# A change to a kernel

A Trainium2 kernel in raw Bass. Each change is traced through the code before it is run; then its result is given, and at the end why.

## The inputs

From the reference program:

~~~python
D_MODEL = 2048
BATCH = 1
SEQ = 256
DEPTH = 1
MLA_HEADS = 8
MLA_Q_RANK = 768
MLA_KV_RANK = 512
MLA_NOPE = 128
MLA_ROPE = 64
MLA_V = 128
ROPE_THETA = 10000.0
Q_BLOCK = 128
NSA_HEADS = 8
NSA_GROUPS = 2
NSA_HPG = NSA_HEADS // NSA_GROUPS
NSA_DK = 192
NSA_DV = 128
CMP_LEN = 32
CMP_STRIDE = 16
CMP_HIDDEN = 256
SLC_LEN = 64
SLC_TOPN = 16
WINDOW = 512
N_BRANCH = 3
NSA_Q_BLOCK = 64
REL_BUCKETS = 32
REL_MAX_DIST = 128
D_FF = 5632
EPS = 1e-6
MIX_WIDTH = MLA_HEADS * MLA_V + NSA_HEADS * NSA_DV
IN_SPLITS = (
    MLA_Q_RANK,
    MLA_KV_RANK,
    MLA_ROPE,
    NSA_HEADS * NSA_DK,
    N_BRANCH * NSA_GROUPS * NSA_DK,
    N_BRANCH * NSA_GROUPS * NSA_DV,
    NSA_HEADS * N_BRANCH,
)
D_IN = sum(IN_SPLITS)
kernel_name = 'hybrid_mla_nsa_macaron_adaln'
_drawn_inputs = setup_inputs
def setup_inputs(seed: int = 0) -> dict:
    key = jax.random.key(seed)
    keys = iter(jax.random.split(key, 40))
    L, D = DEPTH, D_MODEL
    def nrm(shape, s=1.0):
        return jax.random.normal(next(keys), shape, jnp.float32) * s
    def w(shape, fan_in, s=1.0):
        return nrm(shape, s * fan_in ** -0.5)
    def gain(shape):
        return 1.0 + nrm(shape, 0.02)
    return {
        'x': nrm((BATCH, SEQ, D)),
        'c': nrm((BATCH, D)),
        'w_ada': w((L, D, 9 * D), D, 0.5),
        'b_ada': nrm((L, 9 * D), 0.02),
        'norm_ffn1': gain((L, D)),
        'w1_gate': w((L, D, D_FF), D),
        'w1_up': w((L, D, D_FF), D),
        'w1_down': w((L, D_FF, D), D_FF),
        'norm_mix': gain((L, D)),
        'w_in': w((L, D, D_IN), D),
        'mla_q_norm': gain((L, MLA_Q_RANK)),
        'w_uq': w((L, MLA_Q_RANK, MLA_HEADS * (MLA_NOPE + MLA_ROPE)), MLA_Q_RANK),
        'mla_kv_norm': gain((L, MLA_KV_RANK)),
        'w_ukv': w((L, MLA_KV_RANK, MLA_HEADS * (MLA_NOPE + MLA_V)), MLA_KV_RANK),
        'pe_cmp_k': nrm((L, CMP_LEN, NSA_DK), 0.1),
        'w_cmp_k1': w((L, CMP_LEN * NSA_DK, CMP_HIDDEN), CMP_LEN * NSA_DK),
        'w_cmp_k2': w((L, CMP_HIDDEN, NSA_DK), CMP_HIDDEN),
        'pe_cmp_v': nrm((L, CMP_LEN, NSA_DV), 0.1),
        'w_cmp_v1': w((L, CMP_LEN * NSA_DV, CMP_HIDDEN), CMP_LEN * NSA_DV),
        'w_cmp_v2': w((L, CMP_HIDDEN, NSA_DV), CMP_HIDDEN),
        'rel_bias': nrm((REL_BUCKETS, NSA_HEADS), 0.1),
        'w_out': w((L, MIX_WIDTH, D), MIX_WIDTH),
        'norm_ffn2': gain((L, D)),
        'w2_gate': w((L, D, D_FF), D),
        'w2_up': w((L, D, D_FF), D),
        'w2_down': w((L, D_FF, D), D_FF),
        'norm_final': gain((D,)),
    }
def setup_inputs(seed=0):
    import zlib
    import numpy as np
    out = dict(_drawn_inputs(seed))
    spreads = {}
    factors = {'b_ada': 3.779,
     'norm_ffn1': 8.0,
     'norm_mix': 8.0,
     'mla_q_norm': 8.0,
     'mla_kv_norm': 8.0,
     'pe_cmp_k': 8.0,
     'w_cmp_k1': 3.644,
     'w_cmp_k2': 3.633,
     'pe_cmp_v': 40.092,
     'rel_bias': 24.502,
     'norm_ffn2': 23.001,
     'norm_final': 8.504}
    for name, (base, spread) in spreads.items():
        noise = np.random.default_rng([zlib.crc32(name.encode()), seed]).standard_normal(out[name].shape)
        drawn = base * np.exp(spread * noise) if base else spread * noise
        out[name] = __import__('jax').numpy.asarray(drawn.astype(out[name].dtype))
    for name, factor in factors.items():
        out[name] = (out[name] * factor).astype(out[name].dtype)
    return out
~~~

## The kernel

This version passes the check below. Parts that the changes do not touch are left out, as marked.

~~~python
from contextlib import ExitStack
import numpy as np
import concourse.bass as bass
from concourse import mybir
P = 128
F32 = mybir.dt.float32
F32R = mybir.dt.float32r
ALU = mybir.AluOpType
ACT = mybir.ActivationFunctionType
AX = mybir.AxisListType
D, SEQ, FF = 2048, 256, 5632
TT = SEQ // P
KD = D // P
KF = FF // P
CW = 512
Q_RANK, KV_RANK, ROPE, NOPE, VD = 768, 512, 64, 128, 128
HEADS = 8
DK = NOPE + ROPE
# ... lines 19 to 28 left out
C_NK = C_NQ + HEADS * DK
# ... lines 30 to 41 left out
REDO = 2
# ... lines 43 to 67 left out
    if stage in ("uq", "ukv"):
# ... lines 69 to 78 left out
    for stage, (units, panels) in STAGES.items():
# ... lines 80 to 89 left out
def count_chunks():
# ... lines 91 to 96 left out
    for stage, u, accs in where:
# ... lines 98 to 100 left out
    before, steps, uses, last, step = {}, {}, [0, 0], [None, None], 0
    for (stage, u), chunks in of.items():
# ... lines 103 to 116 left out
class Unit:
    def __init__(self, stage, first, i=None, step=1, times=1):
        self.stage, self.first, self.i, self.step, self.times = stage, first, i, step, times
    def at(self, f):
        v = [f(self.first + r * self.step) for r in range(self.times)]
        if self.i is None or self.times == 1:
            return v[0]
        by = v[1] - v[0]
        assert all(b - a == by for a, b in zip(v, v[1:])), (self.stage, v)
        return self.i * by + v[0]
    def column(self):
        return self.at(lambda u: (WIN_ORDER[u] if self.stage == "win" else u) * CW)
    def done(self, j):
        return self.at(lambda u: PANELS[self.stage, u, j][0] + 1)
    def slot(self, j):
        return PANELS[self.stage, self.first, j][3]
    def landed(self, j):
        return self.at(lambda u: 16 * PANELS[self.stage, u, j][1])
    def slot_free(self, j):
        if PANELS[self.stage, self.first, j][2] is None:
            return None
        return self.at(lambda u: PANELS[self.stage, u, j][2] + 1)
def units(eng, stage, first, last, step=1):
# ... lines 140 to 144 left out
def before(U):
    return Unit(U.stage, U.first - 1, U.i, U.step, U.times)
# ... lines 147 to 168 left out
def decoder_layer(nc, x, c, w_ada, b_ada, norm_ffn1, w1_gate, w1_up, w1_down, norm_mix, w_in,
# ... lines 170 to 186 left out
    with ExitStack() as ctx:
        def sb(name, shape, dt=F32, within=ctx):
            return within.enter_context(nc.sbuf_tensor(name, shape, dt))
        def sem(name):
            return ctx.enter_context(nc.semaphore(name))
        ident = sb("ident", [P, P])
# ... lines 193 to 205 left out
        norm_tmp = sb("norm_tmp", [P, 2, CW])
# ... lines 207 to 212 left out
        with ExitStack() as s:
            act_sg = sb("silu_gate", [P, TT, CW], within=s)
# ... lines 215 to 235 left out
        with ExitStack() as s:
            act_hi = sb("actT_hi", [P, KF, SEQ], F32R, within=s)
            act_lo = sb("actT_lo", [P, KF, SEQ], F32R, within=s)
# ... lines 239 to 279 left out
        cmp_p = norm_tmp
# ... lines 281 to 299 left out
        ps = ctx.enter_context(nc.psum_tensor("ps", [P, 8, CW], F32))
        T_BANK, ADA_BANK, MISC_BANK = 4, 6, 7
        raw_landed = [sem(f"raw_landed{s}") for s in range(RING)]
        hi_done, lo_done, mm_done = sem("hi_done"), sem("lo_done"), sem("mm_done")
        ada_landed = [sem(f"ada_landed{s}") for s in range(RING)]
        b_landed = [sem(f"b_landed{s}") for s in range(2)]
        acc_step = sem("acc_step")
        acc_turned, mod_done = sem("acc_turned"), sem("mod_done")
        const_landed, x_landed, rel_landed = sem("const_landed"), sem("x_landed"), sem("rel_landed")
        rel_set, rel_rep_set = sem("rel_set"), sem("rel_rep_set")
        ones_set, rows_set = sem("ones_set"), sem("rows_set")
# ... lines 311 to 318 stand in the diff
        nrm["final"] = {m: sem(f"{m}_final") for m in to_rstd[0:3]}
        gat = {n: sem(n) for n in ("gate_turned", "row_done", "row_stored", "gate_landed")}
        res = {n: {m: sem(f"{m}_{n}") for m in ("bank_read", "x_added")} for n in ("dn0", "wout", "dn1")}
        copied = {n: sem(f"copied_{n}") for n in ("win", "uq", "ukv")}
        A = {n: sem(n) for n in ("bias_landed", "kr_turned", "kr_copied",
# ... lines 324 to 328 left out
                                 "cmp_taken", "cmp_ready", "cmp_exped",
                                 "cmp_turned", "cmp_copied", "cmp_pv", "cmp_o", "cmp_w_landed",
                                 "rope_landed", "pads_set", "cmp_pads_set", "pick_set")}
        final_done_act = sem("final_done_act")
# ... lines 333 to 338 stand in the diff
        ROW_BANK = (MISC_BANK, T_BANK + 1)
        LAST_CW, SKEW = D // CW - 1, 3
        ACT_PIECES = [(1, 1), (1, 2)]
        FINAL_PIECES = [(0, 0), (0, 1), (0, 2), (0, 3), (1, 3), (1, 0)]
        KEY_BANK = (T_BANK, 2, T_BANK)
        SHIFT_OF = {"ffn1": 0, "mix": 3, "ffn2": 6}
        RSTD_USE = {"ffn1": 1, "mix": 2, "ffn2": 4}
        half_tmp, half_hi, half_lo = sem("half_tmp"), sem("half_hi"), sem("half_lo")
        def t_bank(n, r):
            return (T_BANK, T_BANK + 1, T_BANK + 2, 2)[r % 4] if n == "mix" else T_BANK + r % NBANKS[n]
# ... lines 349 to 352 left out
        rstd_mm, rstd_b_done = sem("rstd_mm"), sem("rstd_b_done")
# ... lines 354 to 356 left out
        cw_landed = [sem(f"cw_landed{s}") for s in range(CMP_RING)]
        K_BANK, V_BANK, HID_BANK = 7, 3, 7
        half_used = sem("half_used")
        half_landed = [sem(f"half_landed{s}") for s in range(HALF_RING)]
        redo_step, redo_mm, redo_sum = sem("redo_step"), sem("redo_mm"), sem("redo_sum")
# ... lines 362 to 367 stand in the diff
            return 2 * (q - START_CHUNKS) + p // RING + 1 + min(q - START_CHUNKS, 4)
        def redo_panel(u, j):
            e, n = j - 3 * RING, u - REDO
            return (e, n, n % 2 * RING + e) if e >= 0 and 0 <= n < 4 else None
        tile_done = sem("tile_done")
        TILE_BASE, n_units = {}, 0
        for stage in ("dn0", "win", "wout", "dn1"):
# ... lines 375 to 377 left out
        def bank_of(U):
            return 2 * (U.first % 2) if U.stage in ("dn0", "wout", "dn1") else 0
# ... lines 380 to 388 left out
        def _(sp):
            def load(U, j, src, width=CW):
# ... lines 391 to 394 left out
                sp.dma_start(dst, src).then_inc(raw_landed[U.slot(j)], 16)
            def columns(w, k, U, width=CW):
                return w[:, k:k + 2, bass.ds(U.column(), width)]
            def load_ada(U, e, p):
                col = U.at(lambda u: ada_column(ADA_OF[U.stage, u][e][0]))
                q0, a = ADA_OF[U.stage, U.first][e]
                if p == 0:
# ... lines 402 to 405 left out
                    sp.dma_start(b_row[0:1, a, :], b_ada[0:1, bass.ds(col * CW, CW)]).then_inc(b_landed[a], 16)
                if U.stage == "gu0" and p < RING and REDO < U.first <= REDO + 4:
                    sp.wait_ge(redo_step, 8 * (U.first - REDO - 1) + 2 * p + 2)
                if U.stage == "gu0":
# ... lines 410 to 412 left out
                sp.dma_start(ada_raw[:, p % RING, :].rearrange("p (k n) -> p k n", k=2),
                             w_ada_t[:, 2 * p:2 * p + 2, bass.ds(col * CW, CW)]).then_inc(ada_landed[p % RING], 16)
            def store_gate(f):
                sp.wait_ge(gat["row_done"], f + 1)
                sp.dma_start(gate_scratch.ap()[f].rearrange("(k p) -> k p", p=P), gate_row[:, :])\
                    .then_inc(gat["row_stored"], 16)
# ... lines 419 to 424 stand in the diff
                    if U.stage in ("dn0", "dn1") and U.first == 0:
                        f = 0 if U.stage == "dn0" else 2
                        if j == 14:
                            store_gate(f)
# ... lines 429 to 434 stand in the diff
                    panel(U, j)
                    if U.stage == "gu0" and redo_panel(U.first, j) is not None:
                        e, n, p = redo_panel(U.first, j)
                        sp.wait_ge(acc_step, ada_steps(U, 0, 2 * (RING + e) + 2))
# ... lines 439 to 462 left out
            for i in range(START_CHUNKS):
                for j in range(4):
                    gate_up(0)(Unit("gu0", i // 4), i % 4 * 4 + j)
# ... lines 466 to 468 left out
            for u in range(REDO, REDO + 5):
                load_unit(Unit("gu0", u), gate_up(0))
            for U in units(sp, "gu0", REDO + 5, STAGES["gu0"][0]):
                load_unit(U, gate_up(0))
            load_unit(Unit("dn0", 0), rows_of(down_w[0]))
            for U in units(sp, "dn0", 1, STAGES["dn0"][0]):
# ... lines 475 to 478 left out
            sp.wait_ge(mm_done, Unit("dn0", D // CW - 1).done(KF // 2 - 1))
# ... lines 480 to 483 left out
            for p in range(CMP_FIRST, STAGES["win"][0]):
                U = Unit("win", p)
                for j in range(STAGES["win"][1]):
# ... lines 487 to 489 left out
                    for m in cmp_load_after((p - CMP_FIRST) * STAGES["win"][1] + j):
# ... lines 491 to 493 left out
                        for rows, src, first in (((slice(0, P), k1[0:P], 0),),
                                                 ((slice(0, ROPE), k1[P:DK], 0), (slice(ROPE, P), k1[P:DK], CMP_LEN // 2)),
                                                 ((slice(0, P), v1, 0),))[which]:
                            sp.dma_start(cw_ring[rows, slot * 2 * CW:(slot + 1) * 2 * CW].rearrange("p (l n) -> p l n", l=4),
                                         src[:, first + l0:first + l0 + 4, :]).then_inc(cw_landed[slot], 16)
# ... lines 499 to 543 left out
        def _(pool):
# ... lines 545 to 567 left out
            pool.wait_ge(mm_done, Unit("dn0", D // CW - 1).done(KF // 2 - 1))
# ... lines 569 to 599 left out
        def _(pe):
# ... lines 601 to 642 left out
            def turn_norm(n, r, src):
# ... lines 644 to 652 left out
                for kk in range(2):
                    for t in range(TT):
                        dst = ps[:, t_bank(n, r), (kk * TT + t) * P:(kk * TT + t + 1) * P]
                        mm = pe.transpose(dst, src(2 * r % KD + kk, t), ident[:, :])
# ... lines 657 to 701 left out
                            more(j)
                        elif j == RING - 2:
                            spread_tile(n, 1)
            def rounds_ahead(n, r, src=x_tile):
# ... lines 706 to 719 stand in the diff
            def turn_redone():
                pe.wait_ge(redo_sum, 3 * TT)
                pe.wait_ge(gu[0]["actT_lo_done"], 2 * order(0, REDO + 4))
                for b in range(2):
                    for kk in range(2):
                        for t in range(TT):
                            mm = pe.transpose(ps[:, T_BANK + b, (kk * TT + t) * P:(kk * TT + t + 1) * P],
# ... lines 727 to 733 stand in the diff
                def more(j):
                    if j == 0:
                        turn_norm("ffn2", BY_TILE["ffn2"], x_tile)
                if fresh:
                    first_panels("ffn2", U, 2, lambda j: 2 * (j % 2), ready, more)
                for j in range(RING if fresh else 0, KD):
                    if fresh:
# ... lines 741 to 744 left out
                    elif j == 0:
                        pe.wait_ge(gu[f]["silu_done"], U.at(lambda u: 2 * order(f, u)))
                    elif j == 1:
                        pe.wait_ge(gu[f]["prod_done"], U.at(lambda u: 2 * order(f, u)))
# ... lines 749 to 756 stand in the diff
                        turn_redone()
            def turn_gate(f):
                pe.wait_ge(mod_done, GATE_CHUNKS[f])
                c0 = GATE_SEG[f] * KD
                pe.transpose(ps[0:KD, MISC_BANK, 0:P], mod_cols[:, c0:c0 + KD], ident[:, :]).then_inc(gat["gate_turned"], 1)
            def down_unit(f, U):
# ... lines 763 to 765 left out
                for j in range(L - skewed):
                    if j == L - 2 and U.first == 0:
                        pe.wait_ge(gu[f]["actT_lo_done"], 2 * order(f, FF // CW))
                        if f == 0:
                            pe.wait_ge(redo_sum, 4 * TT)
                    def tile_ready(t):
                        if j == 0 and U.first > 1:
                            pe.wait_ge(done, U.at(lambda u: 2 * (u - 2) + t + 1))
                        elif j == 0 and U.first == 1:
                            pe.wait_ge(gu[f]["prod_done"], 2 * order(f, FF // CW))
                        elif j == 0:
                            pe.wait_ge(gu[f]["silu_done"], 2 * order(f, FF // CW))
# ... lines 778 to 785 stand in the diff
                        turn_gate(2 * f)
                if skewed and f == 0:
                    last_panels(U, (act_hi, act_lo), lambda j: turn_ada(U, 1) if j == 20 else None)
                elif skewed:
                    last_panels(U, (act_hi, act_lo))
            pe.wait_ge(const_landed, 16 * 10)
            pe.transpose(ps[:, MISC_BANK, 0:NV], v_rows[:, :], ident[0:NV, 0:NV]).then_inc(v_turned, 1)
            def turn_start(q):
                turn_ada(Unit("start", q), 0)
            def first_panel(i, e):
# ... lines 796 to 801 left out
                panel(Unit("gu0", u), j, (hT_hi, hT_lo), j // 2 * 2, 2 * (j % 2), j < 2, j >= KD - 2)
# ... lines 803 to 813 left out
            spread_rstd("ffn1", T_BANK)
# ... lines 815 to 833 left out
            def first_rounds(n, src, added=None):
                if n in BY_TILE:
                    spread_tile(n, 0)
                for r in range(NBANKS[n]):
# ... lines 838 to 841 left out
                    if n == "mix" and r == 3:
                        pe.wait_ge(res["dn0"]["bank_read"], 2 * LAST_CW + 1)
                    turn_norm(n, r, src)
            for u in range(REDO, REDO + 5):
                gate_up_unit(0, Unit("gu0", u), False)
            for U in units(pe, "gu0", REDO + 5, FF // CW):
                gate_up_unit(0, U, False)
            down_unit(0, Unit("dn0", 0))
            for u in range(1, D // CW):
                down_unit(0, Unit("dn0", u))
            def project_in(U, width=CW):
                L = STAGES["win"][1]
                def ready(j, t):
                    if j == 0:
                        pe.wait_ge(res["dn0"]["bank_read"], 2 * LAST_CW)
# ... lines 857 to 914 left out
            def turn_keys(r):
                k0 = C_NK + 2 * r * DK
                pe.wait_ge(copied["win"], win_copied((k0, k0 + 2 * DK)))
                for i in range(2):
                    for t in range(TT):
                        k0 = C_NK + (2 * r + i) * DK
# ... lines 921 to 1140 left out
            gate_up_unit(1, Unit("gu1", 0), True)
            for a, b in ((1, 5), (5, FF // CW)):
                for U in units(pe, "gu1", a, b):
                    gate_up_unit(1, U, False)
            down_unit(1, Unit("dn1", 0))
            for u in range(1, D // CW):
                down_unit(1, Unit("dn1", u))
        @block.scalar
        def _(act):
            def hi(U, j):
# ... lines 1151 to 1154 left out
                    act.wait_ge(mm_done, free)
                act.activation(part(U, w_hi, s), part(U, raw, s), ACT.Copy).then_inc(hi_done, 1)
            def silu(f, U):
                act.wait_ge(mm_done, U.done(KD - 2))
# ... lines 1159 to 1169 stand in the diff
                act.wait_ge(nrm[n]["mean"], 1)
                act.activation(stat[:, 2, 0:w], stat[:, 1, 0:w], ACT.Sqrt).then_inc(nrm[n]["root"], 1)
            def x_squares(n, added, U):
                c0 = U.at(lambda u: u * CW)
                for t in range(TT):
                    if added is not None:
                        act.wait_ge(added, U.at(lambda u: 2 * u + t + 1))
                    act.activation(norm_tmp[:, t, :], x_sb[:, t, bass.ds(c0, CW)], ACT.Square,
                                   accum_out=x_sq[:, t, bass.ds(U.at(lambda u: u), 1)]).then_inc(nrm[n]["squares"], 1)
                act.wait_ge(nrm[n]["squares"], U.at(lambda u: 2 * u + 2))
            def last_squares(n, added, t):
                c0 = LAST_CW * CW
                act.wait_ge(added, 2 * LAST_CW + t + 1)
                act.activation(act_sg[:, t, :], x_sb[:, t, c0:c0 + CW], ACT.Square,
# ... lines 1184 to 1188 left out
            def copy_rstd_tile(n, t):
                act.wait_ge(rstd_mm, RSTD_USE[n] + t)
                act.activation(rstd_b[:, t * P:(t + 1) * P], ps[:, MISC_BANK, t * P:(t + 1) * P], ACT.Copy)\
                   .then_inc(rstd_b_done, 1)
            def hi_half(n, t, r):
                act.wait_ge(half_tmp, half_count(n, t, r))
                for kk in range(2):
                    k, at = 2 * r + kk, kk * SEQ + t * P
                    ins = act.activation(hT_hi[:, k, t * P:(t + 1) * P], norm_tmp[:, r % 2, at:at + P], ACT.Identity,
                                         bias=shift_col(n, k))
                ins.then_inc(half_hi, 1)
            def first_hi(r):
                act.wait_ge(nrm["ffn1"]["tmp_done"], r + 1)
                k, src = 2 * r % KD, norm_tmp[:, r % 2, :]
                if 2 * r < KD:
                    ins = act.activation(hT_hi[:, k:k + 2, :].rearrange("p k n -> p (k n)"), src, ACT.Copy)
                else:
                    act.wait_ge(mod_done, r // 2 + 1)
                    act.wait_ge(mm_done, Unit("gu0", 0).done(k + 1))
                    for kk in range(2):
                        ins = act.activation(hT_hi[:, k + kk, :], src[:, kk * SEQ:(kk + 1) * SEQ], ACT.Identity,
                                             bias=shift_col("ffn1", k + kk))
                ins.then_inc(nrm["ffn1"]["T_hi_done"], 1)
            def spill(b):
                act.wait_ge(mm_done, Unit("gu0", 0).done(KD - 2 + b // 2))
                for t in range(TT):
                    act.activation(unshifted[:, b + t, :], ps[:, b + t, :], ACT.Copy).then_inc(spilled, 1)
# ... lines 1216 to 1219 left out
            def redo_hi():
                for b in range(2):
                    act.wait_ge(redo_turned, b + 1)
                    act.activation(act_hi[:, 2 * b:2 * b + 2, :].rearrange("p k n -> p (k n)"), ps[:, T_BANK + b, :], ACT.Copy)\
                       .then_inc(redo_act, 1)
            def round_hi(n, r, T, k):
                if n == "o":
                    act.wait_ge(nrm[n]["turned"], r + 1)
                    src = ps[:, T_BANK + r % NBANKS[n], :]
                else:
                    act.wait_ge(nrm[n]["tmp_done"], rounds(n, r))
                    src = norm_tmp[:, r % 2, :]
                if n in ("mix", "ffn2"):
                    for kk in range(2):
                        ins = act.activation(T[:, k + kk, :], src[:, kk * SEQ:(kk + 1) * SEQ], ACT.Identity,
                                             bias=shift_col(n, k + kk))
                else:
                    ins = act.activation(T[:, k:k + 2, :].rearrange("p k n -> p (k n)"), src, ACT.Copy)
                ins.then_inc(nrm[n]["T_hi_done"], 1)
            def copy_rstd(n, bank):
                act.wait_ge(rstd_mm, RSTD_USE[n])
                act.activation(rstd_b[:, :], ps[:, bank, 0:SEQ], ACT.Copy).then_inc(rstd_b_done, 1)
            def copy_gate(f):
# ... lines 1243 to 1245 left out
                act.activation(gate_row[:, :], ps[0:KD, MISC_BANK, 0:P], ACT.Copy, scale=GATE_FACTOR[f])\
                   .then_inc(gat["row_done"], 1)
            def copy_out(stage, U, dst, bank, width=CW):
                at = U.column()
                for t in range(TT):
                    wait_products(act, U, t)
                    act.activation(dst[:, t, bass.ds(at, width)], ps[:, bank + t, 0:width], ACT.Copy)\
                       .then_inc(copied[stage], 1)
            dma = act.dma_start
            dma(ident[:, :], ident_c).then_inc(const_landed, 16)
# ... lines 1256 to 1287 left out
                    hi(U, j)
                    if j % per == 0:
                        round_hi(n, j // per, hT_hi, j // per * 2)
            def gate_up_unit(f, U):
                for j in range(KD):
# ... lines 1293 to 1299 stand in the diff
                    if f == 0 and (U.first, j) == (REDO + 4, 10):
                        redo_hi()
            def down_unit(f, U):
                for j in range(STAGES[U.stage][1]):
                    hi(U, j)
# ... lines 1305 to 1311 stand in the diff
                    elif j == 3:
                        x_squares(("mix", "final")[f], res[U.stage]["x_added"], before(U))
            def copy_bias_rows(first, last):
                for h in range(first, last):
                    act.wait_ge(rev_mm, h + 1)
                    act.activation(rev_b[:, h, :], ps[:, bias_bank(h), 0:384], ACT.Copy, scale=1.0 / SCALE).then_inc(rev_done, 1)
# ... lines 1318 to 1321 left out
            for u in range(D // CW):
                x_squares("ffn1", None, Unit("dn0", u))
            root("ffn1", TT)
            def start_hi(i, e):
                hi(Unit("gu0", i // 4), i % 4 * 4 + e)
            start_hi(0, 0)
            copy_bias_rows(4, 6)
            copy_rstd("ffn1", T_BANK)
# ... lines 1330 to 1346 left out
            for u in range(REDO, REDO + 2):
                gate_up_unit(0, Unit("gu0", u))
            act.wait_ge(rev_done, HEADS + 1)
            dma(bias_scratch.ap(), rev_b[:, :, :]).then_inc(rev_stored, 16)
            for u in range(REDO + 2, REDO + 5):
                gate_up_unit(0, Unit("gu0", u))
            for U in units(act, "gu0", REDO + 5, FF // CW):
                gate_up_unit(0, U)
            down_unit(0, Unit("dn0", 0))
            for U in units(act, "dn0", 1, D // CW):
                down_unit(0, U)
            def copy_keys(r):
                act.wait_ge(A["k_turned"], r + 1)
                act.activation(key_pair(kT128, r),
                               ps[:, T_BANK, :].rearrange("p (k n) -> p k n", k=2), ACT.Copy).then_inc(A["kT_copied"], 1)
# ... lines 1362 to 1368 left out
            def copy_hidden(i):
                act.wait_ge(A["cw_used"], (CMP_FROM[2], CMP_PANELS)[i])
                act.activation(hid[:, i, :], ps[:, (K_BANK, V_BANK)[i], 0:CMP_HID], ACT.Copy).then_inc(A["hid_done"], 1)
# ... lines 1372 to 1415 left out
            def copy_q(u):
# ... lines 1417 to 1423 left out
                act.activation(qkT[:, e % 2, :], ps[:, T_BANK, :], ACT.Copy).then_inc(A["qk_copied"], 1)
# ... lines 1425 to 1430 left out
            def copy_p(u):
# ... lines 1432 to 1434 left out
                act.activation(probsT[:, u % 2, :], ps[:, 6 + u % 2, 0:3 * P], ACT.Copy).then_inc(A["pT_copied"], 1)
# ... lines 1436 to 1445 left out
            act.activation(krT[ROPE:P, :], ps[ROPE:P, T_BANK + 1, 0:SEQ], ACT.Copy).then_inc(A["kr_copied"], 1)
# ... lines 1447 to 1449 left out
            for s in range(last + 3):
# ... lines 1451 to 1459 left out
                if s == last:
                    for t in range(TT):
                        act.wait_ge(A["cmp_turned"], t + 1)
                        act.activation(cmp_pT[:, t, :], ps[:, T_BANK + t, 0:SEQ], ACT.Copy).then_inc(A["cmp_copied"], 1)
# ... lines 1464 to 1488 left out
            for t, piece in ACT_PIECES:
                sl = slice(piece * CW, (piece + 1) * CW)
                act.activation(x_sb[:, t, sl], x_sb[:, t, sl], ACT.Copy, scale=stat[:, 5, t:t + 1]).then_inc(final_done_act, 1)
        @block.vector
        def _(dve):
# ... lines 1494 to 1566 left out
            def norm_tile(n, t):
                r, e = root_of_tile(n, t)
                dve.tensor_scalar(diag_r[:, t, :], ident[:, :], r, e, ALU.mult, ALU.mult).then_inc(nrm[n]["xn_done"], 1)
            def norm_x(n):
                x_rstd(n)
                for t in range(TT):
                    ins = dve.tensor_scalar(diag_r[:, t, :], ident[:, :], stat[:, 5, t:t + 1], None, ALU.mult)
# ... lines 1574 to 1579 left out
            def round_tmp(n, r):
# ... lines 1581 to 1587 left out
                for kk in range(2):
                    k = 2 * r + kk
                    dst, src = (a[:, kk * SEQ:(kk + 1) * SEQ]
                                for a in (norm_tmp[:, r % 2, :], ps[:, t_bank(n, r), :]))
                    if n == "mla":
                        ins = dve.tensor_scalar(dst, src, v_cols[:, VROWS["q"] + k:VROWS["q"] + k + 1], None, ALU.mult)
                    else:
                        ins = dve.scalar_tensor_tensor(dst, src, scale_cols[:, k:k + 1], rstd_b[:, :], ALU.mult, ALU.mult)
                ins.then_inc(nrm[n]["tmp_done"], 1)
            def round_half(n, t, r):
# ... lines 1598 to 1602 left out
                for kk in range(2):
                    k, at = 2 * r + kk, kk * SEQ + t * P
                    ins = dve.scalar_tensor_tensor(norm_tmp[:, r % 2, at:at + P], ps[:, t_bank(n, r), at:at + P],
                                                   scale_cols[:, k:k + 1], rstd_b[:, t * P:(t + 1) * P], ALU.mult, ALU.mult)
                ins.then_inc(half_tmp, 1)
            def lo_half(n, t, r):
                dve.wait_ge(half_hi, half_count(n, t, r))
                for kk in range(2):
                    k, at = 2 * r + kk, kk * SEQ + t * P
                    ins = dve.scalar_tensor_tensor(hT_lo[:, k, t * P:(t + 1) * P], norm_tmp[:, r % 2, at:at + P],
# ... lines 1613 to 1615 left out
            def round_lo(n, r):
                dve.wait_ge(nrm[n]["T_hi_done"], rounds(n, r))
                for kk in range(2):
                    k = 2 * r + kk
                    ins = dve.scalar_tensor_tensor(hT_lo[:, k, :], norm_tmp[:, r % 2, kk * SEQ:(kk + 1) * SEQ],
                                                   shift_col(n, k), hT_hi[:, k, :].bitcast(F32), ALU.add, ALU.subtract)
                ins.then_inc(nrm[n]["T_lo_done"], 1)
            def o_lo(r):
                dve.wait_ge(nrm["o"]["T_hi_done"], r + 1)
                dve.tensor_tensor(hT_lo[:, 2 * r:2 * r + 2, :].rearrange("p k n -> p (k n)"),
                                  ps[:, T_BANK + r % NBANKS["o"], :],
                                  hT_hi[:, 2 * r:2 * r + 2, :].rearrange("p k n -> p (k n)").bitcast(F32), ALU.subtract)\
                   .then_inc(nrm["o"]["T_lo_done"], 1)
            def product(f, U):
                dve.wait_ge(mm_done, U.done(KD - 1))
                for t in range(TT):
# ... lines 1632 to 1643 stand in the diff
                s = res[U.stage]
                dve.wait_ge(gat["gate_landed"], 16 * (("dn0", "wout", "dn1").index(U.stage) + 1))
                at = U.at(lambda u: u * CW)
                for t in tiles:
                    wait_products(dve, U, t)
                    dve.tensor_tensor(act_sg[:, t, :], ps[:, bank_of(U) + t, :], gate[:, bass.ds(at, CW)], ALU.mult)\
                       .then_inc(s["bank_read"], 1)
                    dve.wait_ge(s["bank_read"], U.at(lambda u: 2 * u + t + 1))
                    xs = x_sb[:, t, bass.ds(at, CW)]
                    dve.tensor_tensor(xs, xs, act_sg[:, t, :], ALU.add).then_inc(s["x_added"], 1)
# ... lines 1654 to 1668 left out
            def first_tmp(r):
# ... lines 1670 to 1674 left out
                for kk in range(2):
                    k, cols = 2 * r % KD + kk, slice(kk * SEQ, (kk + 1) * SEQ)
                    ins = dve.scalar_tensor_tensor(norm_tmp[:, r % 2, cols], ps[:, T_BANK, cols], scale_cols[:, k:k + 1],
                                                   rstd_b[:, :], ALU.mult, ALU.mult)
                ins.then_inc(nrm["ffn1"]["tmp_done"], 1)
            def first_low(r):
                dve.wait_ge(nrm["ffn1"]["T_hi_done"], r + 1)
                k, src = 2 * r % KD, norm_tmp[:, r % 2, :]
                if 2 * r < KD:
                    ins = dve.tensor_tensor(hT_lo[:, k:k + 2, :].rearrange("p k n -> p (k n)"), src,
                                            hT_hi[:, k:k + 2, :].rearrange("p k n -> p (k n)").bitcast(F32), ALU.subtract)
                else:
                    for kk in range(2):
                        ins = dve.scalar_tensor_tensor(hT_lo[:, k + kk, :], src[:, kk * SEQ:(kk + 1) * SEQ],
# ... lines 1689 to 1691 left out
            def start_lo(i, e):
                lo(Unit("gu0", i // 4), i % 4 * 4 + e)
# ... lines 1694 to 1720 left out
            def redo_add(u, j):
# ... lines 1722 to 1724 left out
                for kk in range(2):
                    k, step = 2 * p + kk, 8 * n + 2 * e + kk
                    src = ada_raw[:, e, kk * CW:(kk + 1) * CW]
# ... lines 1728 to 1733 left out
                    else:
                        ins = dve.scalar_tensor_tensor(acc[:, 1, :], src, shift_col("ffn1", k), acc[:, 1, :],
# ... lines 1736 to 1749 left out
            def redo_low():
                for b in range(2):
                    dve.wait_ge(redo_act, TT + b + 1)
                    dve.tensor_tensor(act_lo[:, 2 * b:2 * b + 2, :].rearrange("p k n -> p (k n)"), ps[:, T_BANK + b, :],
                                      act_hi[:, 2 * b:2 * b + 2, :].rearrange("p k n -> p (k n)").bitcast(F32), ALU.subtract)\
                       .then_inc(redo_sum, 1)
            def fresh_unit(U, n, scale, mods, per, prev, gate):
                make_scale(n, scale, mods)
                lo(U, 0)
                residual(prev, gate, (0,))
                norm_tile(n, 0)
                residual(prev, gate, (1,))
# ... lines 1762 to 1787 left out
            def ada_between(U, j):
# ... lines 1789 to 1793 left out
                if U.stage in ("gu0", "gu1") and j == KD - 1:
                    sum_ada(U, 0)
                if U.stage == "dn0" and j in (17, 21):
                    sum_ada(U, int(j == 21))
            def gate_up_unit(f, U):
                for j in range(KD):
# ... lines 1800 to 1806 stand in the diff
                        redo_add(U.first, j)
                    if f == 0 and j == 4 and U.first in (REDO + 2, REDO + 4):
                        redo_shift(U.first // 2 - REDO)
                    if f == 0 and (U.first, j) == (REDO + 4, 6):
                        redo_product()
                    if f == 0 and (U.first, j) == (REDO + 4, 11):
# ... lines 1813 to 1819 left out
            def down_unit(f, U):
                L = STAGES[U.stage][1]
                for j in range(L):
                    lo(U, j)
                    if j == 1:
                        if U.first == 0:
# ... lines 1826 to 1832 stand in the diff
                        scale_by_final()
                    if (U.stage, U.first, j) == ("dn0", LAST_CW, 8):
                        early_mean("mix")
                    ada_between(U, j)
            for u in range(REDO, REDO + 4):
                gate_up_unit(0, Unit("gu0", u))
            dve.wait_ge(rev_stored, 16)
            gate_up_unit(0, Unit("gu0", REDO + 4))
            for U in units(dve, "gu0", REDO + 5, FF // CW):
                gate_up_unit(0, U)
            down_unit(0, Unit("dn0", 0))
            for u in range(1, D // CW):
                down_unit(0, Unit("dn0", u))
            fresh_unit(Unit("win", 0), "mix", 4, 20, 1, Unit("dn0", LAST_CW), gate_b)
            def copy_rope_keys(r):
                dve.wait_ge(A["k_turned"], r + 1)
                dve.tensor_copy(key_pair(kT64, r)[0:ROPE],
                                ps[0:ROPE, T_BANK + 1, :].rearrange("p (k n) -> p k n", k=2))\
                   .then_inc(A["kT64_copied"], 1)
            def copy_positions():
# ... lines 1853 to 1856 left out
                dve.tensor_reduce(pick[:, :], ident[:, :].rearrange("p (l n) -> p n l", n=32), AX.X, ALU.add)\
                   .then_inc(A["pick_set"], 1)
            def add_position(i, rows, dst, src):
                for g in range(GROUPS):
                    for a in range(2):
                        ls = slice(16 * a, 16 * a + 16)
                        blocks = src(g)[:, 16 * a:16 * a + 16 * N_CMP].rearrange("p (n b) -> p b n", b=16)
# ... lines 1864 to 1867 left out
            dve.tensor_reduce(pick[:, :], ident[:, :].rearrange("p (l n) -> p n l", n=32), AX.X, ALU.add)\
# ... lines 1869 to 1877 left out
            for p in range(1, STAGES["win"][0]):
                U = Unit("win", p)
                for j in range(8):
                    lo(U, j)
                    ada_between(U, j)
                    if j == 3 and p in (2, 3, 4):
                        sum_ada(before(U), 0)
# ... lines 1885 to 1942 left out
            def copy_qr(u):
                if u >= NSA:
# ... lines 1945 to 1947 left out
                    dve.tensor_copy(qrT[:, e % 2, :], ps[:, T_BANK + 1, 0:SEQ]).then_inc(A["qr_copied"], 1)
# ... lines 1949 to 1966 left out
            def outputs(u):
# ... lines 1968 to 1975 left out
                for t in range(TT):
                    dst, src = o[:, t, h * VD:(h + 1) * VD], ps[:, u % 2, t * P:(t + 1) * P]
# ... lines 1978 to 2065 left out
            def last_residual(t):
                U, cols = Unit("dn1", LAST_CW), slice(LAST_CW * CW, D)
                wait_products(dve, U, t)
                then_wait(dve.tensor_tensor(act_sg[:, t, :], ps[:, bank_of(U) + t, :], gate_b[:, cols], ALU.mult))
                dve.tensor_tensor(x_sb[:, t, cols], x_sb[:, t, cols], act_sg[:, t, :], ALU.add)\
                   .then_inc(res["dn1"]["x_added"], 1)
# ... lines 2072 to 2115 left out
~~~

## The check

Each version is built for the chip and then run in the instruction-level simulator with its race detector on. The run must end, and the outputs must be finite and agree with the reference within bounds. A version can fail by a data race, a semaphore race, a deadlock, NaN or inf, wrong values, a read of memory that it has not written, or a refusal by the build. The simulator fills memory that was never written with NaN and refuses most reads of bytes that still belong to an earlier tile.

## Change 1, to the kernel above

~~~diff
--- before.py
+++ after.py
@@ -311,8 +311,8 @@
         v_turned, v_done, silu_c_done = sem("v_turned"), sem("v_done"), sem("silu_c_done")
         rev_mm, rev_done, rev_stored = sem("rev_mm"), sem("rev_done"), sem("rev_stored")
         dve_step, pool_step = sem("dve_step"), sem("pool_step")
-        gu = [{n: sem(f"{n}{f}") for n in ("silu_done", "prod_done", "prod_turned", "actT_hi_done",
-                                          "actT_lo_done")} for f in range(2)]
+        gu = [{n: sem(f"{n}{f}") for n in ("silu_done", "prod_done", "actT_hi_done", "actT_lo_done")} for f in range(2)]
+        prod_blocked, prod_landed = sem("prod_blocked"), sem("prod_landed")
         to_rstd, to_T = ("squares", "mean", "root", "xn_done", "tmp_done"), ("turned", "T_hi_done", "T_lo_done")
         nrm = {n: {m: sem(f"{m}_{n}") for m in to_rstd + to_T} for n in ("ffn1", "mix", "ffn2", "mla")}
         nrm["o"] = {m: sem(f"{m}_o") for m in to_T}
@@ -333,6 +333,7 @@
         final_rstd_done = sem("final_rstd_done")
         final_done, final_b_landed, stored = sem("final_done"), sem("final_b_landed"), sem("stored")
         NORM_OF = {"gu0": "ffn1", "win": "mix", "gu1": "ffn2", "wout": "o"}
+        SP_TURNED, ACT_TURNED, LOW_TURNED, BLOCK_DMAS = 8, 11, 12, 32
         ada_after = {"gu0": 4, "dn0": 4, "win": 0, "gu1": 4}
         NBANKS = {"ffn1": 1, "mix": 4, "ffn2": 2, "mla": 2, "o": 3}
         BY_TILE, HALF_BASE = {"mix": 4, "ffn2": 2}, {"mix": 0, "ffn2": 2 * 4}
@@ -362,6 +363,8 @@
         spilled, redo_act, redo_turned = sem("spilled"), sem("redo_act"), sem("redo_turned")
         def order(f, u):
             return u - (f == 0)
+        def turned_before(f, u):
+            return f * (FF // CW - 1) + order(f, u)
         def bias_bank(h):
             return T_BANK + 1 if h == HEADS else h % 4
         def ada_use(q, p):
@@ -419,6 +422,16 @@
             def load_gate(f, dst):
                 sp.wait_ge(gat["row_stored"], 16 * (f + 1))
                 sp.dma_start(dst, gate_scratch.ap()[f:f + 1, :].broadcast_to([P, D])).then_inc(gat["gate_landed"], 16)
+            def turn_blocks(f, U):
+                sp.wait_ge(prod_blocked, U.at(lambda u: 2 * turned_before(f, u) + 2))
+                k0 = U.at(lambda u: 4 * u)
+                for g in range(4):
+                    for b in range(4):
+                        src = norm_tmp[32 * g:32 * g + 32, :, :].rearrange("i t (k b r) -> i t k b r", k=4, b=4)[:, :, :, b, :]
+                        for t in range(TT):
+                            at = t * P + 32 * g
+                            sp.dma_start(act_lo[32 * b:32 * b + 32, bass.ds(k0, 4), at:at + 32].bitcast(F32), src[:, t])\
+                              .then_inc(prod_landed, 16)
             def load_unit(U, panel):
                 chunks = ADA_OF.get((U.stage, U.first), [])
                 for j in range(STAGES[U.stage][1]):
@@ -429,6 +442,10 @@
                         if j == 18:
                             sp.wait_ge(mm_done, Unit(("gu0", "gu1")[f // 2], FF // CW - 1).done(KD - 1))
                             load_gate(f, gate_b[:, :])
+                    if j == SP_TURNED and U.stage in ("gu0", "gu1") and U.first > 0:
+                        turn_blocks(int(U.stage[2]), before(U))
+                    if j == SP_TURNED and U.stage in ("dn0", "dn1") and U.first == 0:
+                        turn_blocks(int(U.stage[2]), Unit("gu" + U.stage[2], FF // CW - 1))
                     p = j - ada_after.get(U.stage, 0)
                     if 0 <= p < 8 * len(chunks):
                         load_ada(U, p // 8, p % 8)
@@ -706,14 +723,6 @@
                 ahead = r + NBANKS[n] - 1
                 if r >= 1 and ahead < KD // 2:
                     turn_norm(n, ahead, src)
-            def turn_products(f, U):
-                pe.wait_ge(gu[f]["prod_done"], U.at(lambda u: 2 * order(f, u) + 2))
-                for b in range(2):
-                    for kk in range(2):
-                        for t in range(TT):
-                            mm = pe.transpose(ps[:, T_BANK + b, (kk * TT + t) * P:(kk * TT + t + 1) * P],
-                                              act_sg[:, t, (2 * b + kk) * P:(2 * b + kk + 1) * P], ident[:, :])
-                    mm.then_inc(gu[f]["prod_turned"], 1)
             def spread_shift(n):
                 pe.wait_ge(redo_step, 16 * (n + 1))
                 pe.matmul(ps[:, MISC_BANK, :], ones[:, :], acc[:, 1, :], start=True, stop=True).then_inc(redo_mm, 1)
@@ -727,7 +736,6 @@
                                               unshifted[:, t, (2 * b + kk) * P:(2 * b + kk + 1) * P], ident[:, :])
                     mm.then_inc(redo_turned, 1)
             def gate_up_unit(f, U, fresh):
-                prev = None if U.first == 0 else before(U)
                 def ready(j, t):
                     if j < 2:
                         pe.wait_ge(res["wout"]["bank_read"], 2 * LAST_CW + t + 1 if j == 1 else 2 * LAST_CW)
@@ -749,8 +757,6 @@
                     panel(U, j, (hT_hi, hT_lo), j // 2 * 2, 2 * (j % 2), j < 2, j >= KD - 2)
                     if j == 13 and (U.stage, U.first) in ADA_OF:
                         turn_ada(U, 0)
-                    if not fresh and j == 1:
-                        turn_products(f, prev)
                     if f == 0 and j == 2 and U.first in (REDO + 2, REDO + 4):
                         spread_shift(U.first // 2 - REDO)
                     if f == 0 and (U.first, j) == (REDO + 4, 9):
@@ -778,8 +784,6 @@
                     panel(U, j, (act_hi, act_lo), 2 * j, bank_of(U), j == 0, j == L - 1, tile_ready=tile_ready)
                     if j == 20 and f == 0:
                         turn_ada(U, 1)
-                    if j == 1 and U.first == 0:
-                        turn_products(f, Unit(f"gu{f}", FF // CW - 1))
                     if j == 14 and f == 0:
                         turn_ada(U, 0)
                     if U.first == 0 and j == 4:
@@ -1159,11 +1163,12 @@
                 for t in range(TT):
                     act.activation(act_sg[:, t, :], ps[:, t, :], ACT.Silu).then_inc(gu[f]["silu_done"], 1)
             def actT(f, U):
+                act.wait_ge(prod_landed, U.at(lambda u: 16 * BLOCK_DMAS * (turned_before(f, u) + 1)))
+                flat = [a[:, :, :].rearrange("p k n -> p (k n)") for a in (act_hi, act_lo)]
                 for b in range(2):
-                    act.wait_ge(gu[f]["prod_turned"], U.at(lambda u: 2 * order(f, u) + b + 1))
                     at = U.at(lambda u: (4 * u + 2 * b) * SEQ)
-                    act.activation(act_hi[:, :, :].rearrange("p k n -> p (k n)")[:, bass.ds(at, CW)],
-                                   ps[:, T_BANK + b, :], ACT.Copy).then_inc(gu[f]["actT_hi_done"], 1)
+                    act.activation(flat[0][:, bass.ds(at, CW)], flat[1][:, bass.ds(at, CW)].bitcast(F32), ACT.Copy)\
+                       .then_inc(gu[f]["actT_hi_done"], 1)
             def load_root_table():
                 act.activation(stat[:, 5, 3:4], ones[:, 0:1], ACT.Sqrt)
             def root(n, w):
@@ -1293,7 +1298,7 @@
                     hi(U, j)
                     if j == 1:
                         silu(f, before(U))
-                    if j == 3:
+                    if j == ACT_TURNED:
                         actT(f, before(U))
                     if f == 0 and (U.first, j) == (REDO + 3, 6):
                         redo_silu()
@@ -1305,7 +1310,7 @@
                     if U.first == 0:
                         if j == 1:
                             silu(f, Unit(f"gu{f}", FF // CW - 1))
-                        if j == 3:
+                        if j == ACT_TURNED:
                             actT(f, Unit(f"gu{f}", FF // CW - 1))
                         if j == 9:
                             copy_gate(2 * f)
@@ -1632,12 +1637,16 @@
                     dve.wait_ge(gu[f]["silu_done"], U.at(lambda u: 2 * order(f, u) + t + 1))
                     dve.tensor_tensor(act_sg[:, t, :], act_sg[:, t, :], ps[:, 2 + t, :], ALU.mult)\
                        .then_inc(gu[f]["prod_done"], 1)
+            def block_products(f, U):
+                for t in range(TT):
+                    dve.wait_ge(gu[f]["prod_done"], U.at(lambda u: 2 * order(f, u) + t + 1))
+                    dve.transpose(norm_tmp[:, t, :], act_sg[:, t, :]).then_inc(prod_blocked, 1)
             def actT_low(f, U):
                 flat = [a[:, :, :].rearrange("p k n -> p (k n)") for a in (act_hi, act_lo)]
                 for b in range(2):
                     dve.wait_ge(gu[f]["actT_hi_done"], U.at(lambda u: 2 * order(f, u) + b + 1))
                     at = U.at(lambda u: (4 * u + 2 * b) * SEQ)
-                    dve.tensor_tensor(flat[1][:, bass.ds(at, CW)], ps[:, T_BANK + b, :],
+                    dve.tensor_tensor(flat[1][:, bass.ds(at, CW)], flat[1][:, bass.ds(at, CW)].bitcast(F32),
                                       flat[0][:, bass.ds(at, CW)].bitcast(F32), ALU.subtract)\
                        .then_inc(gu[f]["actT_lo_done"], 1)
             def residual(U, gate, tiles=range(TT)):
@@ -1800,7 +1809,9 @@
                     lo(U, j)
                     if j == 1:
                         product(f, before(U))
-                    if j == 3:
+                    if j == 2:
+                        block_products(f, before(U))
+                    if j == LOW_TURNED:
                         actT_low(f, before(U))
                     ada_between(U, j)
                     if f == 0 and redo_panel(U.first, j) is not None:
@@ -1826,7 +1837,9 @@
                             product(f, Unit(f"gu{f}", FF // CW - 1))
                         else:
                             residual(before(U), gate_b)
-                    if j == 3:
+                    if j == 2 and U.first == 0:
+                        block_products(f, Unit(f"gu{f}", FF // CW - 1))
+                    if j == LOW_TURNED:
                         if U.first == 0:
                             actT_low(f, Unit(f"gu{f}", FF // CW - 1))
                     if (U.stage, U.first, j) == ("dn1", LAST_CW, 8):
~~~

### Trace

1. The hunks in order.
- Semaphores: `prod_turned` goes from `gu`; `prod_blocked` and `prod_landed` are added.
- Constants: `SP_TURNED, ACT_TURNED, LOW_TURNED, BLOCK_DMAS = 8, 11, 12, 32`.
- `turned_before(f, u)`: a running unit index over both FFNs.
- SP `turn_blocks`: 32 DMAs, `norm_tmp` to `act_lo`; called at j == 8.
- PE: `turn_products` and its two calls are removed (banks 4 and 5, `act_sg` reads).
- ACT `actT`: waits `prod_landed`, copies `act_lo` into `act_hi`; moves from j == 3 to j == 11, in both unit kinds.
- DVE: `block_products` (`act_sg` to `norm_tmp`) at j == 2; `actT_low` now reads `act_lo` in place of PSUM and moves from j == 3 to j == 12.

2. Indices of the block transpose. `dve.transpose(norm_tmp[:, t, :], act_sg[:, t, :])` works per 32×32 block, as the Trainium skill's VectorE page states for this path. So `norm_tmp[32g+i, t, 128k+32b+r]` holds `act_sg[32g+r, t, 128k+32b+i]`. The DMA view "i t (k b r)" fixed at b and t gives [32, 4, 32]. The destination `act_lo[32b+i, k0+k, t*128+32g+r]` is also [32, 4, 32], and it is exactly the transposed product. Both sides take partitions from dim 0. With g=3, b=3, t=1 the destination is partitions 96..127, columns 224..255, inside SEQ = 256. The layout is right.

3. Counts. 4·4·2 = 32 DMAs of 16 make 512 per unit. For f=0, u=1: `turned_before` = 0, SP waits `prod_blocked` >= 2, ACT waits `prod_landed` >= 512. For f=0, u=10: index 9, waits 20 and 5120. For f=1, u=0: 1·10+0 = 10, waits 22 and 5632. For f=1, u=10: index 20, waits 42 and 10752. Unit 0 of gu0 is left to the redo path, consistent with `order(0, 1)` = 0. SP's `load_unit` starts gu0 at REDO = 2, so its first turn is of unit 1. No gap in the counts.

4. Does unit u+1's transpose overwrite `norm_tmp` while unit u's DMAs still read it? DVE reaches `block_products` at j == 2 of the next unit only after `actT_low` at j == 12 here, which waits `actT_hi_done`; ACT raises that after waiting for the full `prod_landed`. All 512 increments mean all data landed. The chain closes it.

5. Does the next `silu` overwrite `act_sg` before the transpose has read it? ACT's `actT` waits `prod_landed`, which follows SP's `prod_blocked` wait, which follows both transposes. The next `silu` is later on ACT. The removed PE reads needed the same cover, and this supplies it.

6. `norm_tmp` against `x_squares`: ACT writes it at j == 3 of dn0 unit 1 onwards. The last turned unit's DMAs are waited for by ACT at j == 11 of dn0 unit 0, earlier on the same engine. On gu1, DVE's own `lo_half` waits `half_hi` and its `round_lo` waits `T_hi_done`, so the ACT readers are done before the first `block_products`. Ordered.

7. In-place reads: `actT_low` writes `act_lo` over the same bytes it reads, same dtype size and same order, with both inputs starting at partition 0. ACT's read of these bytes finished, because DVE waits `actT_hi_done` for that b. The bytes were written by the DMAs, 128 partitions × 4 k × 256 columns in all. Nothing is read unwritten here.

8. What else waited on the moved instructions? The consumers of `actT_lo_done` on PE are `down_unit` at j == L - 2 and `turn_redone`. In `down_unit`, L = KF / 2 = 22 pairs at most or 44 panels by `L = STAGES[U.stage][1]`; `mm_done` is taken at `KF // 2 - 1`, so L = 22 and L - 2 = 20. ACT at j == 11 and DVE at j == 12 come before the panel that needs them, since PE is waiting at 20. No cycle appears from that wait, leaving ring depth aside, as the panel code is omitted.

9. `turn_redone` is the other one: `pe.wait_ge(gu[0]["actT_lo_done"], 2 * order(0, REDO + 4))`. With REDO = 2, `order(0, 6)` = 5, so the wait is for 10. Which DVE instruction brings the value to 10? `actT_low` adds 2 per call and is the only incrementer printed. Units 2, 3, 4, 5 turn units 1, 2, 3, 4: that makes 8. Unit 6 turns unit 5: 10, now at j == 12 of unit 6, formerly j == 3.

10. Where does PE stand when it waits? The call is under `(U.first, j) == (REDO + 4, 9)`, so PE stops at j = 9 of unit 6 until DVE has done j = 12 of unit 6. Is DVE able to get there? Its `actT_low` for b=0 needs `actT_hi_done` >= 2·5−2+1 = 9, raised by ACT's `actT` at j == ACT_TURNED = 11 of unit 6.

11. Can ACT reach j = 11? At `(U.first, j) == (REDO + 4, 10)` it calls `redo_hi()`, whose first line is `act.wait_ge(redo_turned, b + 1)`. `redo_turned` is incremented only in `turn_redone`, after the PE wait of step 9. So ACT at j = 10 waits for PE at j = 9; PE waits for `actT_lo_done` = 10; DVE needs ACT at j = 11. ACT's stream is in program order, so j = 11 never issues. The cycle is closed.

12. Could another increment break it? Before that point `actT_lo_done` stands at 8 and `actT_hi_done` at 8. DVE independently has its (REDO + 4, 11) redo step ahead of j = 12; the call line is left out, but the cycle through ACT does not need it. Before the change, `actT` and `actT_low` at j == 3 preceded both j = 9 and j = 10, which is why the wait was satisfiable.

13. Earlier failure? Units 2 to 5 run the new path without the redo wait, and steps 2 to 7 find it ordered and in bounds. Operands: the DVE transpose is SBUF to SBUF in fp32, and the DMAs are plain fp32 copies on HWDGE, with no cast and no PSUM.

14. Weighing. The cycle PE (unit 6, j=9), DVE (j=12), ACT (j=11 behind j=10) is certain on every schedule, and nothing earlier is seen to fail. The forecast is that the run stops in unit 6 of gu0 with these engines waiting on each other.

Verdict before the run: it deadlocks (chance of passing: 3 in 100).

### Result

The version deadlocked.

~~~text
DeadlockException: Deadlock detected!
simulate(): machine quiescent with 51 timeline(s) still parked — deadlock:
  core 0 I-11397: parked on SemWait { wait: SyncWait { sync_type: semaphore, id: 254, ant_name: Some("redo_turned"), wait_mode: sem_ge_imm, wait_value: Some(1), wait_reg: None }, receive_overhead_ns: 8 }
  core 0 I-13868: parked on SemWait { wait: SyncWait { sync_type: semaphore, id: 104, ant_name: Some("hi_done"), wait_mode: sem_ge_imm, wait_value: Some(108), wait_reg: None }, receive_overhead_ns: 7 }
  core 0 I-2986: parked on SemWait { wait: SyncWait { sync_type: semaphore, id: 106, ant_name: Some("mm_done"), wait_mode: sem_ge_imm, wait_value: Some(264), wait_reg: None }, receive_overhead_ns: 35 }
[cut]
~~~

## Trying a fix

Steps 9 to 11 already found this fault. The message's `redo_turned` >= 1 is ACT's wait in `redo_hi()`; its `hi_done` >= 108 is likely DVE's `lo` of unit 6, j=11 (6·16+12). `mm_done` >= 264 is left unassigned. PE's stale wait for 10 guarded bank reads that `actT_low` no longer makes.

~~~diff
--- before.py
+++ after.py
@@ -729,5 +729,4 @@
             def turn_redone():
                 pe.wait_ge(redo_sum, 3 * TT)
-                pe.wait_ge(gu[0]["actT_lo_done"], 2 * order(0, REDO + 4))
                 for b in range(2):
                     for kk in range(2):
~~~

`turn_redone` keeps `redo_sum` >= 6, likely reached by `redo_product()` at DVE j=6, so PE at j=9 releases ACT at j=10 and `actT` at j=11. Banks 4 and 5 have no product readers now; their earlier rstd and bias readers should be ordered through DVE's stream and `rev_stored`. A left-out reader, or a second fault in the unrun loop, dn0 or gu1 with their DMA turns, is the remaining risk. Chance of passing: 80 in 100.

The patched version passed the check.

The pass confirms that unit 6 gets past the redo and that nothing later in the run fails; the patched version was not run on a chip. It cures the fault: one obsolete wait is gone, and the block transposes, the DMAs and the new places j == 11 and j == 12 stay. It gives up none of the change. The try rested on left-out lines for `redo_product()`, the `hi_done` park and the earlier readers of the two banks.

## Why change 1 failed

The deciding rule is program order within each engine's stream, read from the code: an increment placed behind a wait cannot help to satisfy that wait. With both calls at j == 3 PE's wait could be met, and it kept PE from overwriting `T_BANK` and `T_BANK + 1` before `actT_low` had read them. The redo writes chunks 0 to 3 of `act_hi` and `act_lo`, while turned units start at chunk 4, so the wait has no other printed purpose. A chip would hang too: the Trainium skill's page on debugging hangs lists unsatisfiable semaphore waits as a cause.

The trace in hindsight. The forecast was right. Step 11 decided it, on the counts of steps 9 and 10, which recompute. The run of the patched version, with that one wait gone, bears out for the simulator the layout, counts and orderings of steps 2 to 7 and the operands of step 13. Step 8 rested on left-out lines for L and ring depth. Step 12 named a left-out DVE call, which its argument does not need. DVE likely parked before j = 12, in `lo` of panel 11, which needs a conversion that ACT makes after j = 10. No second fault was named, and the run showed none.

To carry over. When a change moves a producer later in an engine's program, find every wait on its semaphore and check that the waiter's own later increments do not gate, directly or through other engines, that engine before the producer's new place. When results leave PSUM banks, check whether waits that guarded those banks still have a purpose.
